# A change to a kernel

A Trainium2 kernel in Tile. Each change is traced through the code before it is run; then its result is given, and at the end why.

## The inputs

From the reference program:

~~~python
D_MODEL = 1024
BATCH = 1
SEQ = 1024
DEPTH = 1
CHUNK = 64
PLE_DIM = 256
MIX_WIDTH = D_MODEL // 2
N_BRANCH = 3
A_HEAD_DIM = 64
A_HEADS = MIX_WIDTH // A_HEAD_DIM
A_LEFT_CHUNKS = 8
A_BAND = (A_LEFT_CHUNKS + 1) * CHUNK
REL_CLIP = 128
B_KERNEL = 31
C_HEAD_DIM = 128
C_HEADS = MIX_WIDTH // C_HEAD_DIM
C_CONV = 4
D_FF = 4 * D_MODEL
ALPHA = (2 * DEPTH) ** 0.25
BETA = (8 * DEPTH) ** -0.25
LN_EPS = 1e-5
RMS_EPS = 1e-6
NEG_INF = -1e30
IN_SIZES = ([MIX_WIDTH] * 3
            + [2 * MIX_WIDTH]
            + [MIX_WIDTH] * 4
            + [C_HEADS] * 2
            + [D_MODEL] * N_BRANCH)
IN_WIDTH = sum(IN_SIZES)
kernel_name = "hybrid_streaming_encoder_block"
_first_inputs = setup_inputs
_narrow_inputs = setup_inputs
~~~

The reference program's inputs, by name, type and shape:

~~~text
x: float32 [1, 1024, 1024]
p: float32 [1, 1, 1024, 256]
w_in: float32 [1, 1024, 7688]
rel_bias: float32 [1, 8, 257]
conv_w: float32 [1, 31, 512]
conv_bias: float32 [1, 512]
conv_ln_g: float32 [1, 512]
conv_ln_b: float32 [1, 512]
dn_conv_w: float32 [1, 4, 1536]
dn_a_log: float32 [1, 4]
dn_dt_bias: float32 [1, 4]
dn_norm_g: float32 [1, 128]
w_branch: float32 [1, 3, 512, 1024]
w_out: float32 [1, 1024, 1024]
ln1_g: float32 [1, 1024]
ln1_b: float32 [1, 1024]
w_up: float32 [1, 1024, 4096]
w_down: float32 [1, 4096, 1024]
w_pe_gate: float32 [1, 1024, 1024]
w_pe_proj: float32 [1, 256, 1024]
ln2_g: float32 [1, 1024]
ln2_b: float32 [1, 1024]
~~~

## The kernel

This version passes the check below.

~~~python
import math
from contextlib import ExitStack
import concourse.bass as bass
import concourse.tile as tile
from concourse import mybir
from concourse.masks import make_identity
from concourse._compat import with_exitstack
F32 = mybir.dt.float32
F32R = mybir.dt.float32r
AF = mybir.ActivationFunctionType
ALU = mybir.AluOpType
AX = mybir.AxisListType
P = 128
T = 1024
D = 1024
NT = T // P
NK = D // P
MIX = 512
NH = 8
HD = 64
CH = 4
DFF = 4096
PLE = 256
KB = 31
KC = 4
ALPHA = 2.0 ** 0.25
LN_EPS = 1e-5
RMS_EPS = 1e-6
BIG = 1e30
MAXF = 3e38
O_QA, O_KA, O_VA, O_UB = 0, 512, 1024, 1536
O_QC, O_KC, O_VC, O_ZC, O_BC = 2560, 3072, 3584, 4096, 4608
O_GATE = (4616, 5640, 6664)
def bc_last(ap, n):
    return bass.AP(tensor=ap.tensor, offset=ap.offset, ap=[list(a) for a in ap.ap] + [[0, n]])
def bc_mid(ap, n):
    a = [list(x) for x in ap.ap]
    return bass.AP(tensor=ap.tensor, offset=ap.offset, ap=[a[0], [0, n]] + a[1:])
def rows_bcast(ap, n):
    a = [list(x) for x in ap.ap]
    return bass.AP(tensor=ap.tensor, offset=ap.offset, ap=[[0, P], [1, n]])
@with_exitstack
def hybrid_block(ctx, tc, x, xT, pT, w_in, relb, conv_w, conv_b, cln_g, cln_b, dnw, a_log, dt_bias,
                 norm_g, w_branch, w_out, ln1_g, ln1_b, w_up, w_down, w_pg, w_pp, ln2_g, ln2_b, out,
                 stop=None, dbg=None):
    nc = tc.nc
    V, S, G, PE, SY = nc.vector, nc.scalar, nc.gpsimd, nc.tensor, nc.sync
    cst = ctx.enter_context(tc.tile_pool(name="cst", bufs=1))
    wp = ctx.enter_context(tc.tile_pool(name="wp", bufs=1))
    gp = ctx.enter_context(tc.tile_pool(name="gp", bufs=1))
    mp = ctx.enter_context(tc.tile_pool(name="mp", bufs=1))
    scoped = [None]
    def phase(name):
        if scoped[0] is not None:
            scoped[0].close()
        st = ExitStack()
        pool = st.enter_context(tc.tile_pool(name=name, bufs=1))
        scoped[0] = st
        def alloc(shape, dt, tag, bufs, name):
            return pool.tile(shape, dt, tag=tag, bufs=bufs, name=name)
        return alloc
    ps = ctx.enter_context(tc.tile_pool(name="ps", bufs=1, space=bass.MemoryType.PSUM))
    dr = ctx.enter_context(tc.tile_pool(name="dr", bufs=1, space=bass.MemoryType.DRAM))
    NSLOT = 30
    def slot(shape, dt=F32, name="g"):
        return gp.tile(shape, dt, tag="g", bufs=NSLOT, name=name)
    def tiny(shape, name):
        return mp.tile(shape, F32, tag="tiny", bufs=8, name=name)
    NBANK = {"pj": 2, "fj": 2, "m": 4}
    def bank(tag, shape=(P, 512), name="b"):
        return ps.tile(list(shape), F32, tag=tag, bufs=NBANK[tag], name=name)
    ident = cst.tile([P, P], F32, name="ident")
    make_identity(nc, ident)
    ones = cst.tile([P, P], F32, name="ones")
    V.memset(ones, 1.0)
    triU = cst.tile([P, P], F32, name="triU")
    G.affine_select(out=triU, in_=ones, pattern=[[1, P]], compare_op=ALU.is_ge, fill=0.0, base=0,
                    channel_multiplier=-1)
    nhalf = cst.tile([P, 64], F32, name="nhalf")
    V.memset(nhalf, -0.5)
    def cload(src, shape, name):
        t = cst.tile(shape, F32, name=name)
        SY.dma_start(t, src)
        return t
    def split_lo(eng, lo, src, hi):
        eng.tensor_tensor(lo, src, hi.bitcast(F32), ALU.subtract)
    def wload(src, kt, cols, name, tag="w", width=528, bufs=(2, 6)):
        n = kt * cols
        raw = wp.tile([P, width], F32, tag=tag + "r", bufs=bufs[0], name=name + "r")[:, :n]
        hi = wp.tile([P, width], F32R, tag=tag + "h", bufs=bufs[1], name=name + "h")[:, :n]
        lo = wp.tile([P, width], F32R, tag=tag + "l", bufs=bufs[1], name=name + "l")[:, :n]
        return wsplit(src, raw, hi, lo, kt)
    def wsplit(src, raw, hi, lo, kt):
        rv = raw.rearrange("p (k c) -> p k c", k=kt)
        c0 = 0
        for s in (src if isinstance(src, list) else [src]):
            w = s.shape[-1]
            SY.dma_start(rv[:, :, c0:c0 + w], s)
            c0 += w
        S.activation(hi, raw, AF.Copy)
        split_lo(G, lo, raw, hi)
        return hi.rearrange("p (k c) -> p k c", k=kt), lo.rearrange("p (k c) -> p k c", k=kt)
    def fload(src, kt, cols, name):
        return wload(src, kt, cols, name, "f", 512, (2, 2))
    def wview(w, k0, kt, c0, cols):
        return w[k0 * P:(k0 + kt) * P, c0:c0 + cols].rearrange("(k p) c -> p k c", p=P)
    def wcols(w, c0, cols, name, extra=None):
        ws = []
        for k0 in range(0, NK, 2):
            src = wview(w, k0, 2, c0, cols)
            if extra is not None:
                src = [src, wview(w, k0, 2, extra[0], extra[1])]
            ws.append(wload(src, 2, cols + (extra[1] if extra else 0), f"{name}{k0}"))
        return ws
    def wrows(w, c0, name):
        return [wload(wview(w, k0, 4, c0, P), 4, P, f"{name}{k0}") for k0 in (0, 4)]
    class Acc:
        def __init__(self, ps_ap, n):
            self.ps, self.n, self.i = ps_ap, n, 0
        def mm(self, lhsT, rhs):
            PE.matmul(self.ps, lhsT=lhsT, rhs=rhs, start=(self.i == 0), stop=(self.i == self.n - 1))
            self.i += 1
    def mm_b(acts, ws, tag="pj", name="pj", cuts=1):
        for h in range(2):
            r = bank(tag, name=name)
            sl = slice(h * 512, h * 512 + 512)
            n = 512 // cuts
            for c in range(cuts):
                a = Acc(r[:, c * n:(c + 1) * n], 3 * len(acts))
                cs = slice(h * 512 + c * n, h * 512 + (c + 1) * n)
                for k, (xh, xl) in enumerate(acts):
                    wh, wl = ws[k // 4]
                    a.mm(wh[:, k % 4, :], xh[:, cs])
                    a.mm(wh[:, k % 4, :], xl[:, cs])
                    a.mm(wl[:, k % 4, :], xh[:, cs])
            yield h, sl, r
    def mm_a(acc, acts, ws, tsl):
        kt = len(acts) // len(ws)
        for k, (xh, xl) in enumerate(acts):
            wh, wl = ws[k // kt]
            acc.mm(xh[:, tsl], wh[:, k % kt, :])
            acc.mm(xh[:, tsl], wl[:, k % kt, :])
            acc.mm(xl[:, tsl], wh[:, k % kt, :])
    def pow_mh(dst, src, n):
        G.tensor_tensor(dst, src, nhalf[:, :n], ALU.pow)
    xs = [(slot([P, T], F32R, name=f"xh{k}"), slot([P, T], F32R, name=f"xl{k}")) for k in range(NK)]
    xr = []
    for hf in range(2):
        sl = slice(512 * hf, 512 * hf + 512)
        for k in range(NK):
            if hf == 0:
                xr.append(slot([P, T], name="xr"))
            raw = xr[k][:, sl]
            SY.dma_start(raw, xT[k * P:(k + 1) * P, sl])
            S.activation(xs[k][0][:, sl], raw, AF.Copy)
            split_lo(V, xs[k][1][:, sl], raw, xs[k][0][:, sl])
    ya_d = dr.tile([4, P, T], F32, name="ya_d")
    yb_d = dr.tile([4, P, T], F32, name="yb_d")
    yc_d = dr.tile([4, P, T], F32, name="yc_d")
    pp_d = dr.tile([NT, P, D], F32, name="pp_d")
    gc_d = dr.tile([CH * NT, P], F32, name="gc_d")
    glu_d = dr.tile([4, P, T], F32, name="glu_d")
    cv_d = dr.tile([4, P, T], F32, name="cv_d")
    z_d = dr.tile([4, P, T], F32, name="z_d")
    sg_d = dr.tile([3, NK, P, T], F32, name="sg_d")
    ba = cst.tile([P, NT, 8], F32, name="ba")
    nbmask = None
    def v_proj(g):
        vt = [slot([P, 2, 4, P], F32R, name=f"v{g}_{i}") for i in range(4)]
        cols = 264 if g == 0 else 256
        ws = wcols(w_in, O_VA + 256 * g, 256, f"wv{g}", (O_BC, 8) if g == 0 else None)
        for t in range(NT):
            pv = bank("pj", name="pv")
            acc = Acc(pv[:, :cols], 24)
            mm_a(acc, xs, ws, slice(t * P, t * P + P))
            pvv = pv[:, :256].rearrange("p (h d) -> p h d", h=4)
            hi = vt[t // 2][:, t % 2, :, 0:HD]
            S.activation(hi, pvv, AF.Copy)
            split_lo(V, vt[t // 2][:, t % 2, :, HD:P], pvv, hi)
            if g == 0:
                V.tensor_copy(ba[:, t, :], pv[:, 256:264])
        return vt
    def qk_proj(p):
        qs = [slot([P, T], F32R, name=f"q{2*p+e}") for e in range(2)]
        kh = [slot([P, T], F32R, name=f"kh{2*p+e}") for e in range(2)]
        kl = slot([P, T], F32R, name=f"kl{p}")
        w = wrows(w_in, O_QA + P * p, f"wq{p}")
        for h, sl, pq in mm_b(xs, w, name="pq"):
            for e in range(2):
                a, b = (slice(0, 64), slice(64, 128)) if e == 0 else (slice(64, 128), slice(0, 64))
                S.activation(qs[e][a, sl], pq[a, :], AF.Copy, scale=-0.125)
                V.scalar_tensor_tensor(qs[e][b, sl], pq[a, :], -0.125, qs[e][a, sl].bitcast(F32),
                                       ALU.mult, ALU.subtract)
        w = wrows(w_in, O_KA + P * p, f"wk{p}")
        for h, sl, pk in mm_b(xs, w, name="pk"):
            for e in range(2):
                a, b = (slice(0, 64), slice(64, 128)) if e == 0 else (slice(64, 128), slice(0, 64))
                S.activation(kh[e][a, sl], pk[a, :], AF.Copy)
                S.activation(kh[e][b, sl], pk[a, :], AF.Copy)
                split_lo(V, kl[a, sl], pk[a, :], kh[e][a, sl])
        return qs, kh, kl
    def attn_scores(p, e, j, qs, kh, kl, nb):
        own = slice(0, 64) if e == 0 else slice(64, 128)
        res = []
        for b in (2 * j, 2 * j + 1):
            nk = P * min(b + 1, 5)
            k0 = P * max(0, b - 4)
            bo = 640 - nk
            cuts = [(0, nk)] if nk <= 512 else [(0, 320), (320, 640)]
            st = at([P, 640], F32, "st", 5, "st")
            mx = tiny([P, 4], "mx")
            for ci, (c0, c1) in enumerate(cuts):
                sc = bank("m", name="sc")
                n = c1 - c0
                PE.matmul(sc[:, :n], lhsT=qs[e][:, b * P:b * P + P], rhs=kh[e][:, k0 + c0:k0 + c1],
                          start=True, stop=False)
                PE.matmul(sc[:, :n], lhsT=qs[e][own, b * P:b * P + P], rhs=kl[own, k0 + c0:k0 + c1],
                          start=False, stop=True)
                V.tensor_tensor_reduce(out=st[:, c0:c1], in0=sc[:, :n], in1=nb[:, bo + c0:bo + c1],
                                       scale=1.0, scalar=(MAXF if ci == 0 else mx[:, ci - 1:ci]),
                                       op0=ALU.add, op1=ALU.min, accum_out=mx[:, ci:ci + 1])
            nm = len(cuts) - 1
            S.activation(st[:, :nk], st[:, :nk], AF.Exp, scale=-1.0, bias=mx[:, nm:nm + 1],
                         accum_out=mx[:, 2:3])
            V.reciprocal(mx[:, 3:4], mx[:, 2:3])
            G.tensor_scalar(st[:, :nk], st[:, :nk], mx[:, 3:4], 1.0, ALU.mult, ALU.mult)
            res.append((st, k0 // P))
        return res
    def attn_out(p, e, j, sts, vt):
        h = 2 * p + e
        b0, b1 = 2 * j, 2 * j + 1
        lo_k = max(0, b0 - 4)
        full = [kb for kb in range(lo_k, b1) if kb >= max(0, b1 - 4)]
        only0 = [kb for kb in range(lo_k, b1) if kb < max(0, b1 - 4)]
        groups = []
        for i in range(0, len(full), 2):
            groups.append([(kb, q) for kb in full[i:i + 2] for q in (0, 1)])
        tail = [(kb, 0) for kb in only0] + [(b1, 1)]
        if len(groups[-1]) == 2:
            groups[-1] = groups[-1] + tail
        else:
            groups.append(tail)
        tiles = []
        for gr in groups:
            tp = bank("m", name="tp")
            for i, (kb, q) in enumerate(gr):
                st, kfirst = sts[q]
                PE.transpose(tp[:, i * P:(i + 1) * P], st[:, (kb - kfirst) * P:(kb - kfirst + 1) * P], ident)
            n = P * len(gr)
            ph = at([P, 512], F32R, "ph", 2, "ph")
            pl = at([P, 512], F32R, "pl", 2, "pl")
            S.activation(ph[:, :n], tp[:, :n], AF.Copy)
            split_lo(V, pl[:, :n], tp[:, :n], ph[:, :n])
            tiles.append((gr, ph, pl))
            if len(tiles) == 1:
                po = bank("m", name="po")
                n_mm = 2 * (len(full) + len(tail))
                cnt = 0
            i = 0
            while i < len(gr):
                kb, q = gr[i]
                lhs = vt[kb // 2][:, kb % 2, h % 4, :]
                wdt = 2 if i + 1 < len(gr) and gr[i + 1][0] == kb else 1
                oc = slice(0, 256) if wdt == 2 else slice(q * P, q * P + P)
                for pp_ in (ph, pl):
                    PE.matmul(po[:, oc], lhsT=lhs, rhs=pp_[:, i * P:(i + wdt) * P],
                              start=(cnt == 0), stop=(cnt == n_mm - 1), skip_group_check=True)
                    cnt += 1
                i += wdt
        yt = at([P, 256], F32, "yt", 2, "yt")[0:HD, :]
        S.activation(yt, po[64:128, :256], AF.Copy)
        V.tensor_tensor(yt, po[0:64, :256], yt, ALU.add)
        SY.dma_start(ya_d[p, HD * e:HD * e + HD, j * 256:(j + 1) * 256], yt)
    pending = []
    def attn_pair(p, qs, kh, kl, vt):
        for e in range(2):
            h = 2 * p + e
            nb = at([P, 640], F32, "nb", 2, f"nb{h}")
            SY.dma_start(nb, relb[h])
            G.tensor_scalar(nb, nb, -1.0, 1.0, ALU.mult, ALU.mult)
            G.memset(nb[0:64, 576:640], BIG)
            G.memset(nb[64:128, 0:64], BIG)
            for j in range(4):
                pending.append((p, e, j, attn_scores(p, e, j, qs, kh, kl, nb), vt))
                if len(pending) > 1:
                    attn_out(*pending.pop(0))
    vec = {}
    def dn_vectors():
        def vt(name):
            return cst.tile([P, CH, NT], F32, name=name)
        bl = ba[:, :, 0:4].rearrange("p c h -> p h c")
        al = ba[:, :, 4:8].rearrange("p c h -> p h c")
        beta, u, g, e, w1, gc, egc, edec, egl, begc = [vt(n) for n in
                                                      ("beta", "dn_u", "dn_g", "dn_e", "dn_w", "gc", "egc",
                                                       "edec", "egl", "begc")]
        S.activation(beta, bl, AF.Sigmoid)
        V.tensor_tensor(u, al, bc_last(adt[:, 4:8], NT), ALU.add)
        V.tensor_scalar(e, u, -1.0, None, ALU.mult)
        V.tensor_tensor(e, u, e, ALU.max)
        S.activation(e, e, AF.Exp, scale=-1.0)
        V.tensor_scalar(w1, e, 1.0, None, ALU.add)
        S.activation(g, w1, AF.Ln)
        V.tensor_scalar(egc, w1, -1.0, None, ALU.add)
        V.tensor_tensor(e, e, egc, ALU.subtract)
        V.reciprocal(w1, w1)
        V.tensor_tensor(e, e, w1, ALU.mult)
        V.tensor_tensor(g, g, e, ALU.add)
        V.tensor_scalar(u, u, 0.0, None, ALU.max)
        V.tensor_tensor(g, g, u, ALU.add)
        S.activation(adt[:, 0:4], adt[:, 0:4], AF.Exp)
        V.tensor_scalar(adt[:, 0:4], adt[:, 0:4], -1.0, None, ALU.mult)
        V.tensor_tensor(g, g, bc_last(adt[:, 0:4], NT), ALU.mult)
        pg = bank("m", name="pg")
        gf = g.rearrange("p h c -> p (h c)")
        PE.matmul(pg[:, 0:32], lhsT=triU, rhs=gf, start=True, stop=True)
        PE.matmul(pg[:, 32:64], lhsT=ones, rhs=gf, start=True, stop=True)
        V.tensor_copy(gc.rearrange("p h c -> p (h c)"), pg[:, 0:32])
        V.tensor_tensor(edec.rearrange("p h c -> p (h c)"), pg[:, 32:64], gc.rearrange("p h c -> p (h c)"),
                        ALU.subtract)
        S.activation(egl.rearrange("p h c -> p (h c)"), pg[:, 32:64], AF.Exp)
        S.activation(edec, edec, AF.Exp)
        S.activation(egc, gc, AF.Exp)
        V.tensor_tensor(begc, beta, egc, ALU.mult)
        vp = bank("m", name="vp")
        PE.transpose(vp[0:32, 0:P], gc.rearrange("p h c -> p (h c)"), ident)
        vr = at([P, 256], F32, "yt", 2, "yt")
        V.tensor_copy(vr[0:32, 0:P], vp[0:32, 0:P])
        SY.dma_start(gc_d, vr[0:32, 0:P])
        vec.update(beta=beta, gc=gc, edec=edec, egl=egl, begc=begc)
    def dn_proj(h):
        res = []
        for i, off in enumerate((O_QC, O_KC, O_VC)):
            w = wrows(w_in, off + P * h, f"wc{h}{i}")
            cw = dnw_s[:, 4 * i + h, :]
            acc = slot([P, T], name=f"c{i}{h}")
            halo = mp.tile([P, 4], F32, tag="halo", bufs=4, name="halo")
            for hf, sl, pp in mm_b(xs, w, name="pc"):
                S.activation(acc[:, sl], pp, AF.Copy, scale=cw[:, 3:4])
                for s_ in (1, 2, 3):
                    V.scalar_tensor_tensor(acc[:, 512 * hf + s_:512 * hf + 512], pp[:, :512 - s_],
                                           cw[:, 3 - s_:4 - s_], acc[:, 512 * hf + s_:512 * hf + 512],
                                           ALU.mult, ALU.add)
                    if hf == 1:
                        V.scalar_tensor_tensor(acc[:, 512:512 + s_], halo[:, 3 - s_:3], cw[:, 3 - s_:4 - s_],
                                               acc[:, 512:512 + s_], ALU.mult, ALU.add)
                if hf == 0:
                    V.tensor_copy(halo[:, 0:3], pp[:, 509:512])
            S.activation(acc, acc, AF.Silu)
            res.append(acc)
        return res
    def ch3(t):
        return t.rearrange("p (c i) -> p c i", i=P)
    def dn_s1(h, qkv):
        qT, kT, vT = qkv
        def bcast(src, hf):
            t = dn([P, 512], F32, "sd", 4, "bc")
            SY.dma_start(t, rows_bcast(src[4 * hf:4 * hf + 1, :], 512))
            return t
        blk_d = dr.tile([NT, 4, 32, 32], F32, name=f"blk{h}")
        inv_d = dr.tile([NT, 4, 32, 32], F32, name=f"inv{h}")
        brk_d = dr.tile([NT, P], F32, name=f"brk{h}")
        nv = mp.tile([P, 6, NT], F32, tag="nv", bufs=2, name="nv")
        rq, rk, brk, begk, edk = [nv[:, i, :] for i in range(5)]
        LT = dn([P, T], F32, "LT", 1, f"LT{h}")
        aT = slot([P, T], name=f"aT{h}")
        kdec = slot([P, T], name=f"kdec{h}")
        DTs = []
        for hf in range(2):
            sl = slice(512 * hf, 512 * hf + 512)
            bg = bcast(gc_d[NT * h:NT * h + NT], hf)
            DT = dn([P, 512], F32, "sd", 4, "DT")
            for c4 in range(4):
                V.tensor_scalar(DT[:, c4 * P:(c4 + 1) * P], bg[:, c4 * P:(c4 + 1) * P],
                                vec["gc"][:, h, hf * 4 + c4:hf * 4 + c4 + 1], 0.0, ALU.subtract, ALU.min)
            S.activation(DT, DT, AF.Exp)
            G.affine_select(out=ch3(DT), in_=ch3(DT), pattern=[[0, 4], [1, P]], compare_op=ALU.is_ge,
                            fill=0.0, base=0, channel_multiplier=-1)
            DTs.append(DT)
            for i, src in ((1, kT), (0, qT)):
                tp = bank("pj", name="tk")
                for c4 in range(4):
                    c = hf * 4 + c4
                    PE.transpose(tp[:, c4 * P:(c4 + 1) * P], src[:, c * P:(c + 1) * P], ident)
                if i == 1:
                    S.activation(kdec[:, sl], tp, AF.Copy)
                for c4 in range(4):
                    c = hf * 4 + c4
                    S.activation(tp[:, c4 * P:(c4 + 1) * P], tp[:, c4 * P:(c4 + 1) * P], AF.Square,
                                 accum_out=nv[:, i, c:c + 1])
            tp = bank("pj", name="tv")
            for c4 in range(4):
                c = hf * 4 + c4
                PE.transpose(tp[:, c4 * P:(c4 + 1) * P], vT[:, c * P:(c + 1) * P], ident)
            c8 = slice(hf * 4, hf * 4 + 4)
            V.tensor_tensor(ch3(vT)[:, c8, :], ch3(tp), bc_last(vec["beta"][:, h, c8], P), ALU.mult)
        n2 = nv[:, 0:2, :].rearrange("p a c -> p (a c)")
        V.tensor_scalar(n2, n2, RMS_EPS, None, ALU.add)
        pow_mh(n2, n2, 16)
        V.tensor_scalar(rq, rq, float(P) ** -0.5, None, ALU.mult)
        V.tensor_tensor(brk, vec["beta"][:, h, :], rk, ALU.mult)
        V.tensor_tensor(begk, vec["begc"][:, h, :], rk, ALU.mult)
        V.tensor_tensor(edk, vec["edec"][:, h, :], rk, ALU.mult)
        vp = bank("pj", name="vp")
        PE.transpose(vp[0:NT, 0:P], brk, ident)
        vr = dn([P, P], F32, "vr", 1, "vr")
        V.tensor_copy(vr[0:NT, 0:P], vp[0:NT, 0:P])
        SY.dma_start(brk_d, vr[0:NT, 0:P])
        for hf in range(2):
            sl = slice(512 * hf, 512 * hf + 512)
            c8 = slice(hf * 4, hf * 4 + 4)
            DT = DTs[hf]
            for c4 in range(4):
                V.tensor_scalar(DT[:, c4 * P:(c4 + 1) * P], DT[:, c4 * P:(c4 + 1) * P],
                                rk[:, hf * 4 + c4:hf * 4 + c4 + 1], None, ALU.mult)
            kk = bank("pj", name="kk")
            for c4 in range(4):
                cs = slice((hf * 4 + c4) * P, (hf * 4 + c4 + 1) * P)
                PE.matmul(kk[:, c4 * P:(c4 + 1) * P], lhsT=kT[:, cs], rhs=kT[:, cs], start=True, stop=True)
            V.tensor_tensor(LT[:, sl], kk, DT, ALU.mult)
            V.tensor_tensor(LT[:, sl], LT[:, sl], bcast(brk_d, hf), ALU.mult)
            kq = bank("pj", name="kq")
            for c4 in range(4):
                cs = slice((hf * 4 + c4) * P, (hf * 4 + c4 + 1) * P)
                PE.matmul(kq[:, c4 * P:(c4 + 1) * P], lhsT=kT[:, cs], rhs=qT[:, cs], start=True, stop=True)
            V.tensor_tensor(aT[:, sl], kq, DT, ALU.mult)
        for d in range(4):
            SY.dma_start(blk_d[:, d].rearrange("c j i -> j c i"), ch3(LT)[32 * d:32 * d + 32, :, 32 * d:32 * d + 32])
        for hf in range(2):
            sl = slice(512 * hf, 512 * hf + 512)
            c8 = slice(hf * 4, hf * 4 + 4)
            bg = bcast(gc_d[NT * h:NT * h + NT], hf)
            S.activation(bg, bg, AF.Exp)
            V.tensor_tensor(qT[:, sl], qT[:, sl], bg, ALU.mult)
            V.tensor_tensor(ch3(kT)[:, c8, :], ch3(kdec)[:, c8, :], bc_last(begk[:, c8], P), ALU.mult)
            V.tensor_tensor(ch3(kdec)[:, c8, :], ch3(kdec)[:, c8, :], bc_last(edk[:, c8], P), ALU.mult)
        return dict(qg=qT, W=kT, vb=vT, LT=LT, aT=aT, kdec=kdec, rq=rq, blk_d=blk_d, inv_d=inv_d)
    def dn_inv(h, o):
        blk_d, inv_d = o["blk_d"], o["inv_d"]
        NB = 32
        X = dn([P, T], F32, "X", 1, "X")
        SY.dma_start(X[:NB, :], blk_d.rearrange("c d j i -> (c d) (j i)"))
        tm = dn([P, 256], F32, "tm", 1, "tm")
        Xa = X[:NB, :]
        diag = bass.AP(tensor=Xa.tensor, offset=Xa.offset, ap=[list(Xa.ap[0]), [33, 32]])
        V.memset(diag, 1.0)
        X3 = X[:NB, :].rearrange("p (r c) -> p r c", c=32)
        for jj in range(31):
            nr, ncol = 31 - jj, jj + 1
            L = X[:NB, jj * 32 + jj + 1:jj * 32 + 32]
            R = X3[:, jj, 0:ncol]
            tv = tm[:NB, :nr * ncol].rearrange("p (r c) -> p r c", c=ncol)
            V.tensor_tensor(tv, bc_last(L, ncol), bc_mid(R, nr), ALU.mult)
            V.tensor_tensor(X3[:, jj + 1:32, 0:ncol], X3[:, jj + 1:32, 0:ncol], tv, ALU.subtract)
        G.affine_select(out=X3, in_=X3, pattern=[[1, 32], [-1, 32]], compare_op=ALU.is_ge, fill=0.0, base=0,
                        channel_multiplier=0)
        SY.dma_start(inv_d.rearrange("c d i j -> (c d) (i j)"), X[:NB, :])
    def dn_s2(h, o):
        LT, inv_d = o["LT"], o["inv_d"]
        T3 = dn([P, T], F32, "T3", 1, "T3")
        G.memset(T3, 0.0)
        T4 = ch3(T3)
        for d in range(4):
            SY.dma_start(T4[32 * d:32 * d + 32, :, 32 * d:32 * d + 32], inv_d[:, d].rearrange("c i j -> i c j"))
        TT = dn([P, T], F32, "TT", 1, f"TT{h}")
        TT4 = ch3(TT)
        hfs = (0, 1)
        def prod(name, lhsT, rhs, w=P):
            res = []
            for hf in hfs:
                p = bank("m", name=name)
                for c4 in range(4):
                    l, r = lhsT(hf * 4 + c4), rhs(hf * 4 + c4)
                    PE.matmul(p[0:l.shape[-1], c4 * w:(c4 + 1) * w], lhsT=l, rhs=r, start=True, stop=True)
                res.append(p.rearrange("p (c d) -> p c d", d=w)[:, 0:4, :])
            return res
        def chunk(t, c, rows=slice(0, P), c0=0, c1=P):
            return t[rows, c * P + c0:c * P + c1]
        lo64, hi64 = slice(0, 64), slice(64, 128)
        for hf in hfs:
            V.transpose(TT[:, 512 * hf:512 * hf + 512], T3[:, 512 * hf:512 * hf + 512])
        px = prod("px", lambda c: chunk(LT, c), lambda c: chunk(T3, c))
        for hf in hfs:
            cs = slice(hf * 4, hf * 4 + 4)
            V.tensor_copy(T4[32:64, cs, 0:32], px[hf][32:64, :, 0:32])
            V.tensor_copy(T4[96:128, cs, 64:96], px[hf][96:128, :, 64:96])
        py = prod("py", lambda c: chunk(T3, c), lambda c: chunk(TT, c))
        for hf in hfs:
            cs = slice(hf * 4, hf * 4 + 4)
            V.tensor_scalar(TT4[0:32, cs, 32:64], py[hf][0:32, :, 32:64], -1.0, None, ALU.mult)
            V.tensor_scalar(TT4[64:96, cs, 96:128], py[hf][64:96, :, 96:128], -1.0, None, ALU.mult)
            V.transpose(T4[32:64, cs, 0:32], TT4[0:32, cs, 32:64])
        px = prod("px2", lambda c: chunk(LT, c, lo64), lambda c: chunk(T3, c, lo64, 0, 64), 64)
        for hf in hfs:
            V.tensor_copy(T4[64:128, hf * 4:hf * 4 + 4, 0:64], px[hf][64:128, :, :])
        py = prod("py2", lambda c: chunk(T3, c, hi64, 0, 64), lambda c: chunk(TT, c, hi64, 64, 128), 64)
        for hf in hfs:
            V.tensor_scalar(TT4[0:64, hf * 4:hf * 4 + 4, 64:128], py[hf][0:64, :, :], -1.0, None, ALU.mult)
        pu = prod("pu_", lambda c: chunk(TT, c), lambda c: chunk(o["vb"], c))
        for hf in hfs:
            S.activation(ch3(o["vb"])[:, hf * 4:hf * 4 + 4, :], pu[hf], AF.Copy)
        pw = prod("pw", lambda c: chunk(o["W"], c), lambda c: chunk(TT, c))
        for hf in hfs:
            V.tensor_copy(ch3(o["W"])[:, hf * 4:hf * 4 + 4, :], pw[hf])
    def dn_scan(h, o):
        O = o["vb"]
        ss = mp.tile([P, 8], F32, tag="ss", bufs=4, name="ss")
        st = None
        for c in range(NT):
            cs = slice(c * P, (c + 1) * P)
            pb = bank("m", name="scan")
            pb2 = bank("m", name="scano")
            pk, pss, po = pb[:, 0:P], pb[:, P:2 * P], pb2[:, 0:P]
            vn = O[:, cs]
            if c > 0:
                PE.matmul(pk, lhsT=o["W"][:, cs], rhs=st, start=True, stop=True)
                V.tensor_tensor(vn, vn, pk, ALU.subtract)
                PE.matmul(po, lhsT=o["qg"][:, cs], rhs=st, start=True, stop=False)
            if c < NT - 1:
                PE.matmul(pss, lhsT=o["kdec"][:, cs], rhs=vn, start=True, stop=True)
                ns = mp.tile([P, P], F32, tag="S", bufs=2, name="S")
                if c == 0:
                    V.tensor_copy(ns, pss)
                else:
                    V.scalar_tensor_tensor(ns, st, vec["egl"][:, h, c:c + 1], pss, ALU.mult, ALU.add)
                st = ns
            PE.matmul(po, lhsT=o["aT"][:, cs], rhs=vn, start=(c == 0), stop=True)
            S.activation(vn, po, AF.Copy, scale=o["rq"][:, c:c + 1])
            S.activation(po, po, AF.Square, scale=o["rq"][:, c:c + 1], accum_out=ss[:, c:c + 1])
        return O, ss
    def dn_out(h, O, ss):
        V.tensor_scalar(ss, ss, 1.0 / P, RMS_EPS, ALU.mult, ALU.add)
        r = mp.tile([P, 8], F32, tag="ss", bufs=4, name="r")
        pow_mh(r, ss, 8)
        for hf in range(2):
            sl = slice(512 * hf, 512 * hf + 512)
            c8 = slice(4 * hf, 4 * hf + 4)
            z = dn([P, 512], F32, "z", 1, "z")
            SY.dma_start(z, z_d[h][:, sl])
            S.activation(z, z, AF.Silu)
            V.tensor_tensor(ch3(O)[:, c8, :], ch3(O)[:, c8, :], bc_last(r[:, c8], P), ALU.mult)
            tp = bank("m", name="to")
            for c4 in range(4):
                c = hf * 4 + c4
                PE.transpose(tp[:, c4 * P:(c4 + 1) * P], O[:, c * P:(c + 1) * P], ident)
            V.scalar_tensor_tensor(O[:, sl], tp, ng_s[:, 0:1], z, ALU.mult, ALU.mult)
            SY.dma_start(yc_d[h][:, sl], O[:, sl])
    def b_conv(i, hf):
        H = KB - 1
        t0 = 512 * hf
        t = cp([P, 512 + H], F32, "ci", 1, "ci")
        if hf == 0:
            V.memset(t[:, 0:H], 0.0)
            SY.dma_start(t[:, H:], glu_d[i][:, 0:512])
        else:
            SY.dma_start(t, glu_d[i][:, t0 - H:t0 + 512])
        acc = cp([P, 512], F32, "ca", 1, "ca")
        V.tensor_scalar(acc, t[:, H:], cw_s[:, i, H:KB], cb_s[:, i:i + 1], ALU.mult, ALU.add)
        for s_ in range(1, KB):
            V.scalar_tensor_tensor(acc, t[:, H - s_:H - s_ + 512], cw_s[:, i, H - s_:KB - s_], acc,
                                   ALU.mult, ALU.add)
        SY.dma_start(cv_d[i][:, t0:t0 + 512], acc)
    def ln_aggr(st, n, tag="mv"):
        mv = mp.tile([P, 4], F32, tag=tag, bufs=4, name=tag)
        V.bn_aggr(mv[:, 0:2], st[:, 0:n, :].rearrange("p a b -> p (a b)"))
        V.tensor_scalar(mv[:, 2:3], mv[:, 1:2], LN_EPS, None, ALU.add)
        pow_mh(mv[:, 3:4], mv[:, 2:3], 1)
        return mv
    def b_norm(t):
        ts_ = slice(t * P, t * P + P)
        nm = cp([P, 512], F32, "bcv", 1, "bcv")
        cv = nm.rearrange("p (i t) -> p i t", i=4)
        SY.dma_start(cv, cv_d[:, :, ts_].rearrange("i p t -> p i t"))
        tp = bank("fj", name="tb")
        for i in range(4):
            PE.transpose(tp[:, i * P:(i + 1) * P], cv[:, i, :], ident)
        bst = mp.tile([P, 1, 6], F32, tag="bst", bufs=2, name="bst")
        V.bn_stats(bst[:, 0, :], tp)
        mv = ln_aggr(bst, 1, "bmv")
        V.tensor_scalar(nm[:, :512], tp, mv[:, 0:1], mv[:, 3:4], ALU.subtract, ALU.mult)
        tq = bank("fj", name="tq")
        for i in range(4):
            PE.transpose(tq[:, i * P:(i + 1) * P], nm[:, i * P:(i + 1) * P], ident)
        yb = fs([P, 512], F32, "fs", 3, "yb")
        for i in range(4):
            S.activation(yb[:, i * P:(i + 1) * P], tq[:, i * P:(i + 1) * P], AF.Silu,
                         scale=cg_s[:, i:i + 1], bias=cbb_s[:, i:i + 1])
        SY.dma_start(yb_d[:, :, ts_].rearrange("i p t -> p i t"),
                     yb[:, :512].rearrange("p (i t) -> p i t", i=4))
    def yload(dram):
        res = []
        for i in range(4):
            hi = slot([P, T], F32R, name="yh")
            lo = slot([P, T], F32R, name="yl")
            yr = slot([P, T], name="yr")
            for hf in range(2):
                sl = slice(512 * hf, 512 * hf + 512)
                raw = yr[:, sl]
                SY.dma_start(raw, dram[i][:, sl])
                S.activation(hi[:, sl], raw, AF.Copy)
                split_lo(V, lo[:, sl], raw, hi[:, sl])
            res.append((hi, lo))
        return res
    mix = [None] * NK
    mixs = [None] * NK
    def side_mm(off, name):
        ws = [fload(wview(w_in, k0, 4, off, P), 4, P, name) for k0 in (0, 4)]
        return mm_b(xs, ws, tag="fj", name="fj", cuts=2)
    def side_proj(off, func, dst, name):
        for _, sl, r in side_mm(off, name):
            t = fs([P, 512], F32, "fs", 3, "fs")
            S.activation(t, r, func)
            SY.dma_start(dst[:, sl], t)
    def side_glu(i):
        sg = []
        for _, sl, r in side_mm(O_UB + MIX + P * i, f"fg{i}"):
            t = fs([P, 512], F32, "fs", 3, "fs")
            S.activation(t, r, AF.Sigmoid)
            sg.append(t)
        for h, sl, r in side_mm(O_UB + P * i, f"fa{i}"):
            V.tensor_tensor(sg[h], r, sg[h], ALU.mult)
            SY.dma_start(glu_d[i][:, sl], sg[h])
    def merge(b, dram, first, last):
        ys = yload(dram)
        for d in range(NK):
            wb = [wload(wview(w_branch[b], 0, 4, P * d, P), 4, P, f"wbr{b}{d}")]
            if first:
                mix[d] = slot([P, T], name=f"mix{d}")
            for hf, sl, py in mm_b(ys, wb, name="pbr"):
                sg = fs([P, 512], F32, "fs", 3, "sgl")
                SY.dma_start(sg, sg_d[b, d][:, sl])
                S.activation(sg, sg, AF.Sigmoid)
                if first:
                    V.tensor_tensor(mix[d][:, sl], py, sg, ALU.mult)
                else:
                    V.tensor_tensor(sg, py, sg, ALU.mult)
                    V.tensor_tensor(mix[d][:, sl], mix[d][:, sl], sg, ALU.add)
            if last:
                mh = slot([P, T], F32R, name=f"mh{d}")
                ml = slot([P, T], F32R, name=f"ml{d}")
                S.activation(mh, mix[d], AF.Copy)
                split_lo(V, ml, mix[d], mh)
                mixs[d] = (mh, ml)
    fpool = ctx.enter_context(tc.tile_pool(name="fp", bufs=1))
    def fs(shape, dt, tag, bufs, name):
        return fpool.tile(shape, dt, tag=tag, bufs=bufs, name=name)
    def cp(shape, dt, tag, bufs, name):
        return fpool.tile(shape, dt, tag=tag, bufs=bufs, name=name)
    at = phase("at")
    with tc.high_priority(offset=-1000000):
        for h in range(CH):
            side_proj(O_ZC + P * h, AF.Copy, z_d[h], f"fz{h}")
        adt = cst.tile([P, 8], F32, name="adt")
        SY.dma_start(adt[:, 0:4], rows_bcast(a_log, 4))
        SY.dma_start(adt[:, 4:8], rows_bcast(dt_bias, 4))
        dnw_s = cload(dnw, [P, 12, KC], "dnw_s")
        cw_s = cload(conv_w, [P, 4, KB], "cw_s")
        cb_s = cload(conv_b, [P, 4], "cb_s")
        cg_s = cload(cln_g, [P, 4], "cg_s")
        cbb_s = cload(cln_b, [P, 4], "cbb_s")
        ng_s = cload(norm_g.rearrange("a (p o) -> p (a o)", o=1), [P, 1], "ng_s")
        for i in range(4):
            side_glu(i)
        for n, (b, d) in enumerate([(b, d) for b in range(3) for d in range(NK)]):
            side_proj(O_GATE[b] + P * d, AF.Copy, sg_d[b, d], f"fg{b}{d}")
            if n in (8, 12):
                for i in range(4):
                    b_conv(i, 0 if n == 8 else 1)
            if n in range(12, 12 + 4 * 1, 1):
                b_norm((n - 12) // 1)
            if n in range(17, 17 + 4 * 1, 1):
                b_norm(4 + (n - 17) // 1)
    vt0 = v_proj(0)
    dn_vectors()
    for p in range(4):
        if p == 2:
            vt0 = v_proj(1)
        attn_pair(p, *qk_proj(p), vt0)
    while pending:
        attn_out(*pending.pop(0))
    dn = phase("dn")
    def dn_a(h):
        return dn_s1(h, dn_proj(h))
    def dn_b(h, o):
        dn_s2(h, o)
        dn_out(h, *dn_scan(h, o))
    st = [None] * CH
    st[0] = dn_a(0)
    dn_inv(0, st[0])
    for h in range(1, CH):
        st[h] = dn_a(h)
        dn_b(h - 1, st[h - 1])
        dn_inv(h, st[h])
    dn_b(CH - 1, st[CH - 1])
    merge(0, ya_d, True, False)
    merge(1, yb_d, False, False)
    merge(2, yc_d, False, True)
    def load_rows(src):
        t = slot([P, D], name="lnp")
        SY.dma_start(t, rows_bcast(src, D))
        return t
    eo = phase("eo")
    lg, lb = load_rows(ln1_g), load_rows(ln1_b)
    l1b = cload(ln1_b.rearrange("a (k p) -> p (a k)", p=P), [P, NK], "l1b")
    x1 = [slot([P, D], name=f"x1_{t}") for t in range(NT)]
    xv = x.rearrange("(t p) d -> p t d", p=P)
    lst = [cst.tile([P, 4, 6], F32, name=f"lst{t}") for t in range(NT)]
    def out_cols(q):
        c0 = 256 * q
        ws = wcols(w_out, c0, 256, f"wo{q}")
        for t in range(NT):
            xr = eo([P, 256], F32, "xres", 4, "xres")
            SY.dma_start(xr, xv[:, t, c0:c0 + 256])
            po = bank("m", name="pout")[:, :256]
            mm_a(Acc(po, 24), mixs, ws, slice(t * P, t * P + P))
            V.scalar_tensor_tensor(x1[t][:, c0:c0 + 256], xr, ALPHA, po, ALU.mult, ALU.add)
            V.bn_stats(lst[t][:, q, :], x1[t][:, c0:c0 + 256])
            if q == 3:
                ln1_t(t)
    def ln1_t(t):
        mv = ln_aggr(lst[t], 4)
        V.scalar_tensor_tensor(x1[t], x1[t], mv[:, 0:1], lg, ALU.subtract, ALU.mult)
        S.activation(x1[t], x1[t], AF.Copy, scale=mv[:, 3:4])
        ts_ = slice(t * P, t * P + P)
        for q in range(2):
            tp = bank("pj", name="tx1")
            for i in range(4):
                d = 4 * q + i
                PE.transpose(tp[:, i * P:(i + 1) * P], x1[t][:, d * P:(d + 1) * P], ident)
            for i in range(4):
                mh, ml = mixs[4 * q + i]
                b_ = l1b[:, 4 * q + i:4 * q + i + 1]
                S.activation(mh[:, ts_], tp[:, i * P:(i + 1) * P], AF.Identity, bias=b_)
                V.scalar_tensor_tensor(ml[:, ts_], tp[:, i * P:(i + 1) * P], b_, mh[:, ts_].bitcast(F32),
                                       ALU.add, ALU.subtract)
        G.tensor_tensor(x1[t], x1[t], lb, ALU.add)
    for q in range(4):
        out_cols(q)
    x1s = mixs
    pts = []
    for k in range(2):
        hi = slot([P, T], F32R, name="pth")
        lo = slot([P, T], F32R, name="ptl")
        raw = slot([P, T], name="ptr")
        SY.dma_start(raw, pT[k * P:(k + 1) * P, :])
        S.activation(hi, raw, AF.Copy)
        split_lo(V, lo, raw, hi)
        pts.append((hi, lo))
    for q in range(2):
        cs = slice(512 * q, 512 * q + 512)
        ws = [fload(wview(w_pp, k, 1, 512 * q, 512), 1, 512, f"wpp{q}{k}") for k in range(2)]
        for t in range(NT):
            pp = bank("fj", name="ppp")
            mm_a(Acc(pp, 6), pts, ws, slice(t * P, t * P + P))
            sp = fs([P, 512], F32, "fs", 3, "sp")
            S.activation(sp, pp, AF.Copy)
            SY.dma_start(pp_d[t][:, cs], sp)
    NF = DFF // 256
    ff = phase("ff")
    for f in range(NF):
        hs = []
        for i in range(2):
            w = wrows(w_up, (2 * f + i) * P, f"wu{f}{i}")
            hh = slot([P, T], F32R, name="hh")
            hl = ff([P, T], F32R, "hl", 4, "hl")
            for _, sl, pu in mm_b(x1s, w, name="pu"):
                r = ff([P, 512], F32, "r", 4, "r")
                S.activation(r, pu, AF.Relu)
                S.activation(hh[:, sl], r, AF.Square)
                V.tensor_tensor(r, r, r, ALU.mult)
                split_lo(V, hl[:, sl], r, hh[:, sl])
            hs.append((hh, hl))
        for q in range(2):
            w = [wload(wview(w_down, 2 * f + i, 1, 512 * q, 512), 1, 512, f"wd{f}{q}{i}") for i in range(2)]
            cs = slice(512 * q, 512 * q + 512)
            for t in range(NT):
                pd = bank("m", name="pd")
                mm_a(Acc(pd, 6), hs, w, slice(t * P, t * P + P))
                if f == 0:
                    V.scalar_tensor_tensor(x1[t][:, cs], x1[t][:, cs], ALPHA, pd, ALU.mult, ALU.add)
                else:
                    V.tensor_tensor(x1[t][:, cs], x1[t][:, cs], pd, ALU.add)
    pf = phase("pf")
    lg, lb = load_rows(ln2_g), load_rows(ln2_b)
    def pe_cols(t, ws, c0, n, stat):
        cs = slice(c0, c0 + n)
        pg = bank("pj", name="ppg")[:, :n]
        mm_a(Acc(pg, 24), x1s, ws, slice(t * P, t * P + P))
        pp = pf([P, 512], F32, "pp", 2, "pp")[:, :n]
        SY.dma_start(pp, pp_d[t][:, cs])
        sg = pf([P, 512], F32, "spe", 2, "spe")[:, :n]
        S.activation(sg, pg, AF.Sigmoid)
        V.tensor_tensor(sg, pp, sg, ALU.mult)
        V.tensor_tensor(x1[t][:, cs], x1[t][:, cs], sg, ALU.add)
        V.bn_stats(lst[t][:, stat, :], x1[t][:, cs])
    def ln2_t(t, n):
        mv = ln_aggr(lst[t], n)
        for hf in range(2):
            sl = slice(512 * hf, 512 * hf + 512)
            V.scalar_tensor_tensor(x1[t][:, sl], x1[t][:, sl], mv[:, 0:1], lg[:, sl], ALU.subtract, ALU.mult)
        for hf in range(2):
            sl = slice(512 * hf, 512 * hf + 512)
            V.scalar_tensor_tensor(x1[t][:, sl], x1[t][:, sl], mv[:, 3:4], lb[:, sl], ALU.mult, ALU.add)
            SY.dma_start(out[t * P:(t + 1) * P, sl], x1[t][:, sl])
    ws2 = []
    for i in range(2):
        sh, sl_ = slot([P, T], F32R, name="wsh"), slot([P, T], F32R, name="wsl")
        for k in range(2):
            ws2.append((sh[:, 512 * k:512 * k + 512], sl_[:, 512 * k:512 * k + 512]))
    for k in range(4):
        ws2.append((pf([P, 512], F32R, "wph", 4, "wph"), pf([P, 512], F32R, "wpl", 4, "wpl")))
    for k, (hi, lo) in enumerate(ws2):
        ws2[k] = wsplit(wview(w_pg, k, 1, 512, 512), pf([P, 512], F32, "wpr", 1, "wpr"), hi, lo, 1)
    for q in range(2):
        ws = wcols(w_pg, 256 * q, 256, f"wpg{q}")
        for t in range(NT):
            pe_cols(t, ws, 256 * q, 256, q)
    for t in range(NT):
        if t < NT - 1:
            pe_cols(t, ws2, 512, 512, 2)
            ln2_t(t, 3)
        else:
            for hf in range(2):
                cs = slice(256 * hf, 256 * hf + 256)
                pe_cols(t, [(hi[:, :, cs], lo[:, :, cs]) for hi, lo in ws2], 512 + 256 * hf, 256, 2 + hf)
            ln2_t(t, 4)
    scoped[0].close()
def layout(inputs):
    import numpy as np
    i = {k: np.asarray(v) for k, v in inputs.items()}
    rel = np.clip(np.arange(P)[:, None] + 512 - np.arange(640)[None, :], -128, 128) + 128
    a = dict(
        x=i["x"][0], xT=i["x"][0].T, pT=i["p"][0, 0].T, w_in=i["w_in"][0],
        relb=i["rel_bias"][0][:, rel],
        conv_w=i["conv_w"][0].reshape(KB, 4, P).transpose(2, 1, 0),
        conv_b=i["conv_bias"][0].reshape(4, P).T, cln_g=i["conv_ln_g"][0].reshape(4, P).T,
        cln_b=i["conv_ln_b"][0].reshape(4, P).T,
        dnw=i["dn_conv_w"][0].reshape(KC, 12, P).transpose(2, 1, 0),
        a_log=i["dn_a_log"], dt_bias=i["dn_dt_bias"], norm_g=i["dn_norm_g"],
        w_branch=i["w_branch"][0], w_out=i["w_out"][0], ln1_g=i["ln1_g"], ln1_b=i["ln1_b"],
        w_up=i["w_up"][0], w_down=i["w_down"][0], w_pg=i["w_pe_gate"][0], w_pp=i["w_pe_proj"][0],
        ln2_g=i["ln2_g"], ln2_b=i["ln2_b"])
    return {k: np.ascontiguousarray(v) for k, v in a.items()}
def kernel(**inputs):
    import concourse.bacc as _bacc
    import concourse.tile as _tile
    import numpy as np
    from concourse.bass_utils import run_bass_kernel_spmd as _run
    nc = _bacc.Bacc("TRN2", target_bir_lowering=False, num_devices=1)
    arrays, args = {}, []
    for name, a in layout(inputs).items():
        arrays[f"in_{name}_dram"] = a
        args.append(nc.dram_tensor(f"in_{name}_dram", a.shape, mybir.dt.from_np(a.dtype),
                                   kind="ExternalInput").ap())
    o = nc.dram_tensor("out_0_dram", (T, D), F32, kind="ExternalOutput").ap()
    with _tile.TileContext(nc) as tc:
        hybrid_block(tc, *args, o)
    r = _run(nc, [arrays], core_ids=[0])
    return np.asarray(r.results[0]["out_0_dram"]).reshape(1, T, D)
~~~

## The check

Each version is built for the chip and then run in the instruction-level simulator with its race detector on. The run must end, and the outputs must be finite and agree with the reference within bounds. A version can fail by a data race, a semaphore race, a deadlock, NaN or inf, wrong values, a read of memory that it has not written, or a refusal by the build. The simulator fills memory that was never written with NaN and refuses most reads of bytes that still belong to an earlier tile. Tile gives a tile its slot at its first write; tiles of one tag take their slots in the order in which the code first writes them, while other ready work may be reordered; a deadlock over slots is found when the kernel is built. The race detector takes semaphore waits and drains, with what follows from them, as order. Queue order serves between TensorE's matmuls and transposes, except in the row-tile case below; on another engine it does not order a compute instruction's write after an earlier compute instruction's read, whatever the distance. It also counts as data races, when nothing orders them, two engines on one PSUM bank and 32-partition quadrant, reads included; two matmuls from different row tiles of one tiling mode into one bank and quadrant; and two Pool instructions in which different Q7 cores both read or both write the same 16 partitions, the cores being counted from each operand's start partition. A wait on an engine's compute instruction covers its earlier compute instructions. Most reads of SBUF or PSUM bytes last written under another tensor's name are refused, padding included.

## Change 1, to the kernel above

~~~diff
--- before.py
+++ after.py
@@ -61,7 +61,7 @@
         return alloc
     ps = ctx.enter_context(tc.tile_pool(name="ps", bufs=1, space=bass.MemoryType.PSUM))
     dr = ctx.enter_context(tc.tile_pool(name="dr", bufs=1, space=bass.MemoryType.DRAM))
-    NSLOT = 30
+    NSLOT = 29
     def slot(shape, dt=F32, name="g"):
         return gp.tile(shape, dt, tag="g", bufs=NSLOT, name=name)
     def tiny(shape, name):
@@ -101,7 +101,7 @@
         split_lo(G, lo, raw, hi)
         return hi.rearrange("p (k c) -> p k c", k=kt), lo.rearrange("p (k c) -> p k c", k=kt)
     def fload(src, kt, cols, name):
-        return wload(src, kt, cols, name, "f", 512, (2, 2))
+        return wload(src, kt, cols, name, "f", 512, (2, 3))
     def wview(w, k0, kt, c0, cols):
         return w[k0 * P:(k0 + kt) * P, c0:c0 + cols].rearrange("(k p) c -> p k c", p=P)
     def wcols(w, c0, cols, name, extra=None):
~~~

### Trace

1. The diff, hunk by hunk.
   - `NSLOT = 30` becomes 29. Tag "g" of pool `gp` loses one slot of [P,1024] fp32, 4096 bytes per partition. Every `slot(...)` tile is affected.
   - `fload` goes from `(2, 2)` to `(2, 3)`. Tags "fh" and "fl" of pool `wp` each go from 2 to 3 buffers of [P,512] 4-byte elements; "fr" stays at 2. Shapes, banks and indices are unchanged.

2. Space. Removed: 1 × 1024 × 4 = 4096 bytes. Added: 2 tags × 512 × 4 = 4096 bytes. Both pools are opened for the whole kernel, so the net is zero and closes against the passing total.

3. Tags "fh" and "fl". `side_mm` loads two pairs, `for k0 in (0, 4)`, and `mm_b` reads both; `w_pp` also loads two. Three buffers let one pair of the next projection start early. The need stays at two, so no new cycle arises.

4. Tag "g" at the start. `xs` takes 16, and `xr` 8, which are done with after the splits: 24. `v_proj(0)` takes 4 and `qk_proj(0)` takes 5 (two `qs`, two `kh`, one `kl`): 16+4+5 = 25. Does `qk_proj(1)` make 30 that must live together? Pair 0's five are last read in `attn_scores(0,1,3)`, written before `qk_proj(1)`; the pending `attn_out` reads only `sts` and `vt`. They free without later work, so this is only a delay.

5. At p == 2, `v_proj(1)` allocates while `attn_out(1,1,3)` is still pending on the old `vt`. For j=3, `lo_k = max(0, 6 - 4)` = 2, so it reads old tiles 1, 2 and 3. Live: 16 + 3 + 4 + 5 = 28. Within 29.

6. DeltaNet. Each head holds q, k, v, `aT` and `kdec`, five tiles. With h=1 being made before `dn_b(0)`: 16 + 5 + 5 = 26, the same for h=2 and h=3. Fits.

7. Merge. `merge(0)` comes after all uses of `xs`: 8 `ys` plus a transient `yr`, then up to 8 `mix`. In `merge(2)` at trip d, live is 8 + (8−d) + 2(d+1) = 18 + d, which is 25 at d=7. Fits.

8. Output and `pts`. `mixs` 16, `lg`/`lb` 2, `x1` 8 = 26. After `ln1_t(7)`, `lg` and `lb` are dead: 24. For k=1 in the `pts` loop: hi0, lo0, raw1, hi1, lo1 make 24 + 5 = 29, `raw0` having been last read by its `split_lo`. Exactly 29, so it fits.

9. Feed-forward. 24 plus two `hh` = 26, and the previous f's two are free once its down matmuls end. Fits.

10. Final phase. `lg, lb = load_rows(ln2_g), load_rows(ln2_b)` takes two new slots: 16 (`x1s = mixs`) + 8 (`x1`) + 2 = 26. Then `sh, sl_ = slot([P, T], F32R, name="wsh"), slot([P, T], F32R, name="wsl")` runs for i = 0, 1: four tiles. First writes come in `wsplit`: k=0 writes sh0 (27) and sl0 (28); k=1 fills their other halves; k=2 writes sh1 (29) by `S.activation(hi, raw, AF.Copy)`, then sl1 by `split_lo(G, lo, raw, hi)`, the 30th.

11. Can any of the 29 free before sl1 is written?
   - `x1s`: every `pe_cols(t, ws2, 512, 512, 2)` reads all eight hi/lo pairs through `mm_a`, after the `ws2` splits. They stay held.
   - `x1[t]`: read and written by those `pe_cols` and by `ln2_t`, ending with the DMA to `out`. The earliest, `x1[0]`, ends in `ln2_t(0, 3)`, after `pe_cols(0, ws2, ...)`, whose accumulation includes `ws2[2]`, whose lo half is sl1.
   - `lg`, `lb`: last read in `ln2_t(7, 4)`.
   - sh0, sl0, sh1: read by the same `ws2` matmuls.

   So sl1 waits for a slot whose release waits on a matmul that reads sl1. Reordering cannot help, since each holder has an access that depends on sl1. The old count of 30 was exactly met here.

12. Ranking. The slot cycle in the final phase is certain on every schedule, and slot cycles are found when the kernel is built, before any value or race can be judged. Space is neutral and the earlier peaks (28, 26, 25, 29) fit. The forecast is a build-time deadlock over tag "g" at the second `wsl` tile.

Verdict before the run: it deadlocks (chance of passing: 3 in 100).

### Result

The version deadlocked.

~~~text
DeadlockException: Deadlock detected!
Tile wpr_17785 (needed by I-17786, InstDMACopy from kernel.py::98) is waiting for a slot of tag 'wpr' (without tag= or offset=, a tile's tag is its name) of pool 'pf' (bufs=1); all of that tag's slots are held by wpr_17781.
Tile wsl_17764 (needed by I-17784, InstTensorTensor from kernel.py::86) is waiting for a slot of tag 'g' of pool 'gp' (bufs=29); all of that tag's slots are held by lnp_17757, lnp_17759, mh0_11113, mh1_11159, mh2_11205, mh3_11251, mh4_11297, mh5_11343, mh6_11389, mh7_11435, ml0_11114, ml1_11160, ml2_11206, ml3_11252, ml4_11298, ml5_11344, ml6_11390, ml7_11436, wsh_17761, wsh_17763, wsl_17762, x1_0_11449, x1_1_11450, x1_2_11451, x1_3_11452, x1_4_11453, x1_5_11454, x1_6_11455, x1_7_11456.
Tile pp_18474 (needed by I-18475, InstDMACopy from kernel.py::789) is waiting for a slot of tag 'pp' (without tag= or offset=, a tile's tag is its name) of pool 'pf' (bufs=2); all of that tag's slots are held by pp_18390, pp_18432.
Tile ppg_18449 (needed by I-18450, InstMatmult from kernel.py::121) is waiting for a slot of tag 'pj' of pool 'ps' (bufs=2); all of that tag's slots are held by ppg_18365, ppg_18407.
If the tiles on a line above must be live at the same time, raise bufs= for their tag or give some of them another tag.
  line 855, in kernel: with _tile.TileContext(nc) as tc:
~~~

## Trying a fix

Steps 10 and 11 found this fault: `wsl_17764` is the second `wsl` tile, and the 29 holders of tag 'g' are those they count. The `wpr` line follows, since `wpr_17781` feeds that split. The change's wider "fh" and "fl" can hold the second pair, idle after `w_pp`.

~~~diff
--- before.py
+++ after.py
@@ -803,8 +803,11 @@
             SY.dma_start(out[t * P:(t + 1) * P, sl], x1[t][:, sl])
     ws2 = []
-    for i in range(2):
+    for i in range(1):
         sh, sl_ = slot([P, T], F32R, name="wsh"), slot([P, T], F32R, name="wsl")
         for k in range(2):
             ws2.append((sh[:, 512 * k:512 * k + 512], sl_[:, 512 * k:512 * k + 512]))
+    for k in range(2):
+        ws2.append((wp.tile([P, 512], F32R, tag="fh", bufs=3, name="wsfh"),
+                    wp.tile([P, 512], F32R, tag="fl", bufs=3, name="wsfl")))
     for k in range(4):
         ws2.append((pf([P, 512], F32R, "wph", 4, "wph"), pf([P, 512], F32R, "wpl", 4, "wpl")))
~~~

The last phase now needs 16 + 8 + 2 + 2 = 28 slots of "g", below 29. Two tiles each of "fh" and "fl" fit in three buffers, whose last earlier users are the `w_pp` loads, finished without any later tile. No byte is added, and `ws2` still has eight pairs in the same order. What remains is an unseen fault behind the first, such as a race on the reused buffers; Tile's releases should order those. Chance of passing: 92 in 100.

The patched version passed the check.

The run confirms that the build no longer deadlocks and that the outputs agree; it was not run on a chip. The patch cures the fault for the check and keeps both lines of the change. The splits for `ws2[2]` and `ws2[3]` now reuse buffers of the earlier weight loads, whose readers need no later tile. Moving only the lo half to "fl" should also do, since `sh1` was the 29th; no run tested that.

## Why change 1 failed

A tile waits for a free slot of its tag, as the message states, and a holder gives up its slot only after its last access. A deadlock arises when, for every holder, that access depends on the tile that waits. Before the change, `NSLOT = 30` exactly covered the peak of the final phase; nothing else protected these lines.

On a chip. The build stops while the instructions are being ordered, so no program exists and nothing reaches a chip.

The trace in hindsight. The forecast was right, and steps 10 and 11 decided it: the count of first writes named the tile that finds no slot, and the list of holders showed that none can leave. The failed instruction is an `InstTensorTensor`, which fits the lo split. The patched version passed with that pair moved out of "g", which bears out the count.

To carry over. When a change lowers the slot count of a shared tag, count the tiles live at each phase's peak in order of first write, and ask whether any holder can be released before the next tile is written. Here the balanced bytes said nothing about that.
